# A change to a kernel

A Trainium2 kernel in Tile. Each change is traced through the code before it is run; then its result is given, and at the end why.

## The inputs

From the reference program:

~~~python
D_MODEL = 1024
BATCH = 1
SEQ = 256
DEPTH = 2
CTX_LEN = 256
GRID_W = 64
HEAD_DIM = 64
ROPE_THETA = 10000.0
EPS = 1e-6
Q_BLOCK = 128
N_BRANCH = 4
BRANCH_WIDTH = 256
A_HEADS = 4
A_KV_HEADS = 2
B_HEADS = 4
B_Q_RANK = 256
B_KV_RANK = 128
B_NOPE = 64
B_ROPE = 32
B_V = 64
C_HEADS = 4
C_KV_HEADS = 2
WINDOW = 128
WIN_BLOCK = 128
POOL_WINDOWS = (2, 4, 8, 16)
POOL_GROUPS = 4
POOL_DIM = 64
D_FF = ((8 * D_MODEL + 3 * 256 - 1) // (3 * 256)) * 256
IN_SPLITS = (A_HEADS * HEAD_DIM, A_KV_HEADS * HEAD_DIM, A_KV_HEADS * HEAD_DIM,
             B_Q_RANK, B_KV_RANK, B_ROPE,
             C_HEADS * HEAD_DIM, C_KV_HEADS * HEAD_DIM, C_KV_HEADS * HEAD_DIM,
             POOL_GROUPS * POOL_DIM, N_BRANCH * D_MODEL)
D_IN = sum(IN_SPLITS)
kernel_name = 'hybrid_prefix_diffusion_block'
_drawn_inputs = setup_inputs
def setup_inputs(seed: int = 0) -> dict:
    key = jax.random.key(seed)
    ks = iter(jax.random.split(key, 32))
    f32 = jnp.float32
    L = DEPTH
    def nrm(shape, fan_in):
        return jax.random.normal(next(ks), shape, f32) * fan_in ** -0.5
    def gain(shape, noise=0.02):
        return 1.0 + noise * jax.random.normal(next(ks), shape, f32)
    return {
        'x': jax.random.normal(next(ks), (BATCH, SEQ, D_MODEL), f32),
        'c': jax.random.normal(next(ks), (BATCH, D_MODEL), f32),
        'ctx': jax.random.normal(next(ks), (BATCH, CTX_LEN, D_MODEL), f32),
        'c_ctx': jax.random.normal(next(ks), (D_MODEL,), f32),
        'ada_w': nrm((L, D_MODEL, 6 * D_MODEL), D_MODEL),
        'ada_b': 0.02 * jax.random.normal(next(ks), (L, 6 * D_MODEL), f32),
        'mix_pre_g': gain((L, D_MODEL)),
        'mix_post_g': gain((L, D_MODEL)),
        'ffn_pre_g': gain((L, D_MODEL)),
        'ffn_post_g': gain((L, D_MODEL)),
        'w_in': nrm((L, D_MODEL, D_IN), D_MODEL),
        'a_qn_g': gain((L, HEAD_DIM)),
        'a_kn_g': gain((L, HEAD_DIM)),
        'b_qa_g': gain((L, B_Q_RANK)),
        'b_kva_g': gain((L, B_KV_RANK)),
        'b_w_qb': nrm((L, B_Q_RANK, B_HEADS * (B_NOPE + B_ROPE)), B_Q_RANK),
        'b_w_kvb': nrm((L, B_KV_RANK, B_HEADS * (B_NOPE + B_V)), B_KV_RANK),
        'c_sink': jax.random.normal(next(ks), (L, C_HEADS), f32),
        'd_w_pool': nrm((L, POOL_GROUPS, POOL_DIM, POOL_DIM), POOL_DIM),
        'd_scale': gain((L, POOL_GROUPS * POOL_DIM), 0.1),
        'w_branch': nrm((L, N_BRANCH, BRANCH_WIDTH, D_MODEL), BRANCH_WIDTH),
        'w_out': nrm((L, D_MODEL, D_MODEL), D_MODEL),
        'w_ffn1': nrm((L, D_MODEL, D_FF), D_MODEL),
        'w_ffn3': nrm((L, D_MODEL, D_FF), D_MODEL),
        'w_ffn2': nrm((L, D_FF, D_MODEL), D_FF),
    }
def setup_inputs(seed=0):
    import zlib
    import numpy as np
    out = dict(_drawn_inputs(seed))
    spreads = {}
    factors = {'mix_pre_g': 3.89,
     'mix_post_g': 3.946,
     'ffn_pre_g': 3.545,
     'ffn_post_g': 4.506,
     'a_qn_g': 8.0,
     'a_kn_g': 8.0,
     'b_qa_g': 8.0,
     'b_kva_g': 8.0,
     'c_sink': 8.0}
    for name, (base, spread) in spreads.items():
        noise = np.random.default_rng([zlib.crc32(name.encode()), seed]).standard_normal(out[name].shape)
        drawn = base * np.exp(spread * noise) if base else spread * noise
        out[name] = jnp.asarray(drawn.astype(out[name].dtype))
    for name, factor in factors.items():
        out[name] = (out[name] * factor).astype(out[name].dtype)
    return out
~~~

## The kernel

This version passes the check below. Parts that the changes do not touch are left out, as marked.

~~~python
from contextlib import ExitStack
import numpy as np
import concourse.bass as bass
import concourse.tile as tile
from concourse import mybir
F = mybir.dt.float32
R = mybir.dt.float32r
BF = mybir.dt.bfloat16
AF = mybir.ActivationFunctionType
ALU = mybir.AluOpType
AX = mybir.AxisListType
D = 1024
NK = 8
LAYERS = 2
D_FF = 2816
NF = D_FF // 128
C_QA, C_KA, C_QBA, C_KVBA, C_QC, C_KC, C_U, C_G = 0, 256, 512, 768, 928, 1184, 1440, 1696
EPS = 1e-6
WB = 8
RB = 4
TB = 2
HB = 3
ZT = 2
PN = 0
OF = 2
FB = 28
GB = 4
PB = 2
FZ = (0, 2, 0, 0, 1)
FILL = (2.0, 1.8)
RATE = (0.3, 0.45, 0.9, 1.0)
CUT = (3, 6)
XPOS = (1, 0)
PUMP = ((0, 20, 2.5, 2.5, 7.5, 15), (15, 0, 30, 20, 2.5, 0))
NEG = -1e30
def shape_tables():
    t = np.arange(256)
    row, col = (t // 64).astype(np.float32), (t % 64).astype(np.float32)
    def rope(rot):
        n = rot // 4
        inv = np.float32(10000.0) ** (-np.arange(n, dtype=np.float32) / np.float32(n))
        ang = np.concatenate([row[:, None] * inv, col[:, None] * inv], axis=-1).astype(np.float32)
        c, s = np.cos(ang).astype(np.float32), np.sin(ang).astype(np.float32)
        return np.concatenate([c, c, -s, s], axis=-1)
    def tok(a):
        return np.ascontiguousarray(a.reshape(2, 128, -1).transpose(1, 0, 2))
    r64, r32 = tok(rope(64)), tok(rope(32))
    pool = np.zeros((4, 256, 256), np.float32)
    for g, w in enumerate((2, 4, 8, 16)):
        for i in range(256):
            a, b = max(i - w // 2, 0), min(i + w - w // 2, 256)
# ... lines 52 to 55 left out
    mask = np.zeros((128, 2, 128), np.float32)
    mask[:, 0][i[None, :] > i[:, None]] = NEG
    mask[:, 1][i[None, :] < i[:, None]] = NEG
    return {"rope64": r64, "rope32": r32, "pool": pool, "mask": mask, "ident": np.eye(128, dtype=np.float32)}
class Backbone:
    def __init__(self, tc, ctx, d):
        self.tc, self.nc, self.d = tc, tc.nc, d
        p = lambda name, bufs=1, **k: ctx.enter_context(tc.tile_pool(name=name, bufs=bufs, **k))
# ... lines 64 to 69 left out
        self.psg = p("psg", 4, space=bass.MemoryType.PSUM)
        self.psa = p("psa", 4, space=bass.MemoryType.PSUM)
        self.H = [tuple(self.hp.tile([128, 512], R, tag=f"h{k}{x}", name="h") for x in "hl") for k in range(NK)]
        self.head = {}
    def act(self, out, in_, func=AF.Copy, **k):
        return self.nc.scalar.activation(out, in_, func, **k)
    def tt(self, out, a, b, op):
        return self.nc.vector.tensor_tensor(out=out, in0=a, in1=b, op=op)
    def ts(self, out, a, s1, s2=None, op0=ALU.mult, op1=ALU.add):
        if s2 is None:
            return self.nc.vector.tensor_scalar(out=out, in0=a, scalar1=s1, scalar2=None, op0=op0)
        return self.nc.vector.tensor_scalar(out=out, in0=a, scalar1=s1, scalar2=s2, op0=op0, op1=op1)
    def stt(self, out, a, s, b, op0, op1):
        return self.nc.vector.scalar_tensor_tensor(out=out, in0=a, scalar=s, in1=b, op0=op0, op1=op1)
    def split(self, h, l, src, scale=None):
        if scale is None:
            self.act(h, src)
            self.tt(l, src, h.bitcast(F), ALU.subtract)
        else:
            self.act(h, src, scale=scale)
            self.stt(l, src, scale, h.bitcast(F), ALU.mult, ALU.subtract)
    def sm(self, n, tag):
        return self.small.tile([128, n], F, tag=tag, name=tag)
    def pow_half(self, v, n, tag):
        r = self.sm(n, "r" + tag)
        self.nc.gpsimd.tensor_tensor(out=r, in0=v, in1=self.mhalf[:, 0:n], op=ALU.pow)
        return r
    def rstd(self, ss, n, n_el, tag):
        v = self.sm(n, "v" + tag)
        self.ts(v, ss, 1.0 / n_el, EPS)
        return self.pow_half(v, n, tag)
    def wpair(self):
        return tuple(self.wp.tile([128, 512], R, tag=x, name=x, bufs=WB) for x in ("wh", "wl"))
    def wload(self, src, nk, n, pair=None):
        raw = self.wp.tile([128, 1024], F, tag="raw", name="raw", bufs=RB)
        rv = raw[:, 0:nk * n].rearrange("p (k n) -> p k n", k=nk)
        self.nc.sync.dma_start(rv, src)
        out, step = [], 512 // n
        for k0 in range(0, nk, step):
            m = min(step, nk - k0)
            h, l = (pair or self.wpair)()
            self.split(h[:, 0:m * n], l[:, 0:m * n], rv[:, k0:k0 + m].rearrange("p k n -> p (k n)"))
            out += [(h[:, i * n:(i + 1) * n], l[:, i * n:(i + 1) * n]) for i in range(m)]
            self.tick()
        return out
    def tick(self):
        self.due += self.rate
        while self.due >= 1:
            self.due -= 1
            next(self.bg, None)
    def background(self, g, rate):
        self.bg, self.rate, self.due = g, rate, 0.0
    def wunit(self, w, c0, n, k0=0, nk=NK, pair=None):
        v = w.rearrange("(k p) n -> p k n", p=128)
        out = []
        step = 1024 // n
        for k in range(k0, k0 + nk, step):
            m = min(step, k0 + nk - k)
            out += self.wload(v[:, k:k + m, c0:c0 + n], m, n, pair)
        return out
    def gemm(self, jobs, nk):
        for k in range(nk):
            for ps, lhs, rhs, opens in jobs:
                (ah, al), (bh, bl) = lhs[k], rhs[k]
                mm, last = self.nc.tensor.matmul, k == nk - 1
                mm(ps, ah, bh, start=k == 0 and opens, stop=False, skip_group_check=True)
                mm(ps, ah, bl, start=False, stop=False, skip_group_check=True)
                mm(ps, al, bh, start=False, stop=last, skip_group_check=True)
    def gemm1(self, ps, lhs, rhs):
        self.gemm([(ps, lhs, rhs, True)], len(lhs))
    def tr(self, out, in_):
        k = in_.shape[0]
        self.nc.tensor.transpose(out, in_, self.ident[0:k, 0:k])
    def pg(self):
        return self.psg.tile([128, 512], F, tag="g", name="g")
    def pa(self):
        return self.psa.tile([128, 512], F, tag="a", name="a")
    def setup(self):
        nc, d, c = self.nc, self.d, self.const
        t = lambda shape, name, dt=F: c.tile(shape, dt, name=name, tag=name)
        self.ident = t([128, 128], "ident")
        cin = self.tp.tile([16, 128], F, tag="cin", name="cin")
# ... lines 152 to 155 left out
        ones = self.tp.tile([128, 128], F, tag="ones", name="ones")
# ... lines 157 to 160 left out
        nc.vector.memset(self.mhalf, -0.5)
        ps = self.pa()
        self.tr(ps[:, 0:16], cin)
        th, u = t([128, 16], "silu_t"), t([128, 16], "silu_u")
        self.cs = t([128, 2, 8], "cs")
        self.act(th, ps[:, 0:16], AF.Tanh, scale=0.5)
        self.stt(u, th, 1.0, ps[:, 0:16], ALU.add, ALU.mult)
        self.ts(self.cs.rearrange("p a b -> p (a b)"), u, 0.5)
        nc.vector.reduce_sum(self.quads, self.ident.rearrange("p (q c) -> p c q", q=4), axis=AX.X)
    def vectors(self, l):
        d, c, g = self.d, self.const, self.nc.sync.dma_start
        vin = self.tp.tile([85, 128], F, tag=f"vin{l}", name="vin")
        row = lambda a: a[l].rearrange("(k p) -> k p", p=128)
        at = 0
        for name in ("mix_pre_g", "ffn_pre_g", "ada_b", "d_scale", "b_qa_g", "b_kva_g", "mix_post_g", "ffn_post_g"):
            r = row(d[name])
            g(vin[at:at + r.shape[0]], r)
            at += r.shape[0]
        yield
        ps = self.pa()
        self.tr(ps[:, 0:85], vin)
        col = c.tile([128, 85], F, tag=f"cols{l}", name="cols")
        self.act(col, ps[:, 0:85])
# ... lines 184 to 186 left out
    def tables(self):
        nc, d, c, g = self.nc, self.d, self.const, self.nc.sync.dma_start
        t = lambda shape, name, dt=F: c.tile(shape, dt, name=name, tag=name)
        self.r64, self.r32 = t([128, 2, 128], "r64"), t([128, 2, 64], "r32")
        g(self.r64, d["rope64"])
        g(self.r32, d["rope32"])
        mf = self.tp.tile([128, 2, 128], F, tag="mf", name="mf")
        g(mf, d["mask"])
        self.mask, self.identb = t([128, 2, 128], "mask", BF), t([128, 128], "identb", BF)
        nc.vector.tensor_copy(self.mask, mf)
        nc.vector.tensor_copy(self.identb, self.ident)
    def layer_consts(self, l):
        nc, d, c = self.nc, self.d, self.const
        t = lambda shape, name, dt=F: c.tile(shape, dt, name=name, tag=name)
        g = nc.gpsimd.dma_start
        gk = t([128, 2, 64], "gk")
        g(gk[:, 0], d["a_qn_g"][l].partition_broadcast(128))
        g(gk[:, 1], d["a_kn_g"][l].partition_broadcast(128))
        self.gk = gk
        self.rg = t([128, 2, 2, 128], "rg")
        for tt in range(2):
            self.tt(self.rg[:, tt, :, 0:64], gk, self.r64[:, tt:tt + 1, 0:64].to_broadcast([128, 2, 64]), ALU.mult)
            for a, b in ((0, 32), (32, 0)):
                self.tt(self.rg[:, tt, :, 64 + a:96 + a], gk[:, :, b:b + 32],
                        self.r64[:, tt:tt + 1, 64 + a:96 + a].to_broadcast([128, 2, 32]), ALU.mult)
        self.sink, self.nsink = t([128, 4], "sink"), t([128, 4], "nsink")
        g(self.sink, d["c_sink"][l].partition_broadcast(128))
        self.ts(self.nsink, self.sink, -1.0)
        wpl = t([128, 2, 128], "wpl")
        nc.vector.memset(wpl, 0.0)
        for i in range(4):
            o = 64 * (i % 2)
            g(wpl[o:o + 64, i // 2, o:o + 64], d["d_w_pool"][l, i])
        self.wpl = wpl
    def ada_first(self, load, vec):
        w = self.d["ada_w"][0].rearrange("(k p) n -> p k n", p=128)
        raw = {}
        for h in range(2):
            for k in range(0, NK, 2):
                for j in range(2):
                    t = self.tp.tile([128, 2, 512], F, tag="ada", name="ada", bufs=16)
# ... lines 228 to 233 left out
        for j in range(2):
            for s in range(2):
                self.mod[0, j, s] = self.const.tile([128, NK], F, tag=f"ada0{j}{s}", name="adac")
        def add(j, h, x, y):
            c = slice(4 * h, 4 * h + 4)
            for s in range(2):
                o = self.mod[0, j, s][:, c]
                self.tt(o, x[:, :, s], o if y is None else y[:, c], ALU.add)
        v = self.vsums()
        for h in range(2):
            cut = (CUT[h], 0)
            ps = [self.pg() for j in range(2)]
            acc = [self.ap_.tile([128, 512], F, tag="acc", name="acc", bufs=2) for s in range(2)]
# ... lines 247 to 260 left out
            for j in range(2):
                row = self.tp.tile([128, 512], F, tag="row", name="row", bufs=4)
                self.act(row[0:2], ps[j][0:2])
                x = pv[:, 8 + 8 * j:16 + 8 * j].rearrange("p (k s) -> p k s", s=2)
                for k in range(4):
                    self.tr(x[:, k], row[0:2, k * 128:(k + 1) * 128])
                add(j, h, x, self.cols[0]["ada"][:, NK:2 * NK] if j else None)
            yield
    def vsums(self):
        return self.small.tile([128, 2, 32], F, tag="vsum", name="vsum", bufs=2)
    def ada_step(self, acc, raw, s, k, first):
        if k == 0:
            first(acc, raw, self.cs[:, s, 0:1])
        else:
            self.stt(acc, raw, self.cs[:, s, k:k + 1], acc, ALU.mult, ALU.add)
    def quad_sums(self, v, acc, tr):
        self.nc.vector.transpose(tr, acc)
        self.nc.vector.reduce_sum(v, tr.rearrange("p (a b) -> p a b", b=32), axis=AX.X)
    def fold_quads(self, ps, v):
        n = v.shape[1] * v.shape[2] // 4
        for i in range(4):
            self.nc.tensor.matmul(ps[32 * i:32 * i + 32, 0:n], self.quads,
                                  v.rearrange("p s (k i) -> p i s k", i=4)[:, i], start=True, stop=True)
    def ada_cols(self, l, j, streams):
        out = {s: self.const.tile([128, NK], F, tag=f"ada{l}{j}{s}", name="adac") for s in streams}
# ... lines 286 to 288 left out
        def load(h, k):
            raw = self.wp.tile([128, 1024], F, tag="raw", name="araw", bufs=RB)
            c = slice(j * D + h * 512, j * D + h * 512 + 512)
            self.nc.sync.dma_start(raw.rearrange("p (k n) -> p k n", k=2), w[:, k:k + 2, c])
            return raw
        pairs = [(h, k) for h in range(2) for k in range(0, NK, 2)][1:]
        ahead = load(0, 0)
        yield
        for h in range(2):
            acc = {s: self.ap_.tile([128, 512], F, tag="acc", name="acc", bufs=2) for s in streams}
            for k in range(NK):
                if k % 2 == 0:
                    raw = ahead
                x = raw[:, k % 2 * 512:k % 2 * 512 + 512]
                for s in streams:
                    self.ada_step(acc[s], x, s, k, lambda o, x, c: self.act(o, x, scale=c))
                if k % 2 and pairs:
                    ahead = load(*pairs.pop(0))
                if k < NK - 1:
                    yield
            for i, s in enumerate(streams):
                self.quad_sums(v[:, s, 16 * h:16 * h + 16], acc[s], raw[:, i * 512:i * 512 + 512])
            yield
        yield
        ps = self.pa()
        self.fold_quads(ps, v[:, streams[0]:streams[-1] + 1])
        for i, s in enumerate(streams):
            self.tt(out[s], ps[:, 8 * i:8 * i + 8], self.cols[l]["ada"][:, j * NK:j * NK + 8], ALU.add)
    def ab(self, l, which, s, cs=(slice(0, NK),)):
        o = {"mix": 0, "ffn": 3}[which]
        sc = self.mod[l, o + 1, s]
        for c in cs:
            self.stt(sc[:, c], sc[:, c], 1.0, self.cols[l][which][:, c], ALU.add, ALU.mult)
        return sc, self.mod[l, o, s]
    def gate_rows(self, l, which, streams, bank):
        out = {}
        j, post = {"mix": (2, "mixp"), "ffn": (5, "ffnp")}[which]
        for s in streams:
            g = out[s] = self.tp.tile([128, D], F, tag="G", name="G", bufs=2)
            col = self.mod[l, j, s]
            self.tt(col, col, self.cols[l][post], ALU.mult)
            parts = [self.small.tile([128, NK], dt, tag="gc" + n, name="gc" + n) for dt, n in ((R, "h"), (R, "l"))]
            self.split(parts[0], parts[1], col)
            for h in range(2):
                ps = bank()
                for i, p in enumerate(parts):
                    dg = self.wp.tile([128, 512], R, tag="wl" if i else "wh", name="dg", bufs=WB)
                    for k in range(4):
                        o, c = dg[:, k * 128:(k + 1) * 128], p[:, 4 * h + k:4 * h + k + 1].bitcast(F)
                        if i:
                            self.act(o, self.ident, scale=c)
                        else:
                            self.ts(o, self.ident, c)
                    self.nc.tensor.matmul(ps, self.onesr, dg, start=i == 0, stop=i == 1)
                self.act(g[:, h * 512:h * 512 + 512], ps)
        return out
    def normed(self, x, ss, out):
        v = self.sm(1, "vn")
        self.ts(v, ss[:, 0:1], ss[:, 1:2], EPS, ALU.add, ALU.add)
        r = self.pow_half(v, 1, "n")
        for h in range(2):
            c = slice(h * 512, h * 512 + 512)
            self.ts(out[:, c], x[:, c], r)
    def turn_in(self, t, x, pss, ks):
        for k in ks:
            if k not in pss:
                pss[k] = self.pa()
            for i in range(2):
                o = i * 256 + t * 128
                self.tr(pss[k][:, o:o + 128], x[:, (k + i) * 128:(k + i + 1) * 128])
    def modulated(self, s, pss, ab, h):
        a, b = ab
        c = slice(s * 256, s * 256 + 256)
        for k, ps in pss.items():
            for i in range(2):
                t = self.tp.tile([128, 256], F, tag="hm", name="hm", bufs=HB)
                src = ps[:, i * 256:(i + 1) * 256]
                sc, bi = a[:, k + i:k + i + 1], b[:, k + i:k + i + 1]
                if i:
                    self.ts(t, src, sc, bi)
                else:
                    self.act(t, src, AF.Identity, scale=sc, bias=bi)
                self.split(h[k + i][0][:, c], h[k + i][1][:, c], t)
    def squares(self, x, junk, tag="ssn"):
        ss = self.sm(2, tag)
        for h in range(2):
            c = slice(h * 512, h * 512 + 512)
            self.act(junk[:, c], x[:, c], AF.Square, scale=1 / 32, accum_out=ss[:, h:h + 1])
        return ss
    def postnorm(self, u, ssp, x, square=True):
        v = self.sm(1, "vp")
        self.ts(v, ssp[:, 0:1], ssp[:, 1:2], EPS, ALU.add, ALU.add)
        r = self.pow_half(v, 1, "p")
        ss = self.sm(2, "ssn")
        for h in range(2):
            c = slice(h * 512, h * 512 + 512)
            self.stt(x[:, c], u[:, c], r, x[:, c], ALU.mult, ALU.add)
            if square:
                self.act(u[:, c], x[:, c], AF.Square, scale=1 / 32, accum_out=ss[:, h:h + 1])
        return ss
    def cols_of(self, h, c):
        return [(a[:, c], b[:, c]) for a, b in h]
    def tok(self, s, t):
        return slice(s * 256 + t * 128, s * 256 + t * 128 + 128)
    def group(self):
        return self.qp.tile([128, 5, 512], R, tag="grp", name="grp", bufs=GB)
    def tok_gemm(self, h, w, n, order, nk):
        out = {}
        for grp in order:
            jobs = []
            for s in grp:
                ps = self.pg()
                for t in range(2):
                    out[s, t] = ps[:, 256 * t:256 * t + n]
                    jobs.append((out[s, t], self.cols_of(h, self.tok(s, t)), w, t == 0))
            self.gemm(jobs, nk)
        return out
    def wide_gemm(self, h, w, nk, tiles, bank):
        pss = {k: bank() for k in tiles}
        self.gemm([(ps, self.cols_of(h, self.tok(*k)), w, True) for k, ps in pss.items()], nk)
        return pss
    def last_gemm(self, h, w, nk, tiles, evac, chain, turn):
        for i, k in enumerate(tiles):
            ps = self.pg()
            self.gemm([(ps, self.cols_of(h, self.tok(*k)), w, True)], nk)
            evac(1, {k: ps})
            chain(k)
            if 0 < i < 3:
                turn(tiles[i - 1])
        return [lambda k=k: turn(k) for k in tiles[min(2, len(tiles) - 1):]]
    def z_unit(self, l, c0, n, hs, streams):
        w = self.wunit(self.d["w_in"][l], c0, n)
        return self.tok_gemm(hs, w, n, [streams], NK).items()
    def put_v(self, grps, s, t, ps):
        o = (2 * s + t) * 128
        for g, grp in enumerate(grps):
            v = grp[:, 4, o:o + 128]
            self.split(v[:, 0:64], v[:, 64:128], ps[:, g])
    def z_gqa(self, l, kind, cq, hs, qs):
        zq = {(s, t): self.qp.tile([128, 6, 64], F, tag="zq", name="zq", bufs=4) for s in (0, 1) for t in range(2)}
        for (s, t), ps in self.head.pop("q", None) or self.z_unit(l, cq, 256, hs, qs):
            self.act(zq[s, t][:, 0:4].rearrange("p a b -> p (a b)"), ps)
        yield FZ[3]
# ... lines 432 to 434 left out
        for (s, t), ps in self.z_unit(l, cq + 256, 256, hs, (0, 1)):
            z = zq[s, t]
            self.act(z[:, 4:6].rearrange("p a b -> p (a b)"), ps[:, 0:128])
            self.put_v(grps, s, t, ps[:, 128:256].rearrange("p (g d) -> p g d", g=2))
            h0 = 0 if s in qs else 4
            zz = z[:, h0:6]
            n = 6 - h0
            if kind == "A":
                sq = self.qp.tile([128, 6, 64], F, tag="zt", name="zsq", bufs=ZT)
                self.tt(sq[:, 0:n], zz, zz, ALU.mult)
                ss = self.sm(8, "ssq")
                self.nc.vector.reduce_sum(ss[:, 0:n], sq[:, 0:n], axis=AX.X)
                r = self.rstd(ss[:, 0:n], n, 64, "q")
                self.tt(zz, zz, r.unsqueeze(2).to_broadcast([128, n, 64]), ALU.mult)
                if s == 1:
                    for a, b, j in ((h0, 4, 0), (4, 6, 1)):
                        if b > a:
                            self.tt(z[:, a:b], z[:, a:b], self.gk[:, j:j + 1].to_broadcast([128, b - a, 64]), ALU.mult)
            if s == 0:
                parts = ((0, 4, self.rg[:, t, 0:1]), (4, 6, self.rg[:, t, 1:2])) if kind == "A" else ((0, 6, self.r64[:, t:t + 1]),)
                self.rope(z, parts, 64)
            yield FZ[4]
# ... lines 457 to 459 left out
        pss = {}
# ... lines 461 to 476 left out
    def rope(self, z, parts, n):
        h = n // 2
        t2 = self.qp.tile([128, 6, 64], F, tag="zt", name="zt", bufs=ZT)
        for a, b, tab in parts:
            w = b - a
            bc = lambda x, m: x.to_broadcast([128, w, m])
            self.tt(t2[:, a:b, 0:h], z[:, a:b, h:n], bc(tab[:, :, n:n + h], h), ALU.mult)
            self.tt(t2[:, a:b, h:n], z[:, a:b, 0:h], bc(tab[:, :, n + h:2 * n], h), ALU.mult)
            self.tt(z[:, a:b, 0:n], z[:, a:b, 0:n], bc(tab[:, :, 0:n], n), ALU.mult)
        a, b = parts[0][0], parts[-1][1]
        self.tt(z[:, a:b, 0:n], z[:, a:b, 0:n], t2[:, a:b, 0:n], ALU.add)
    def scores(self, kind, grp, a, qc, kc):
        if kind == "B":
            q = lambda i: grp[0:96, i, qc]
            k = lambda i: grp[0:96, 2 + i, kc]
            return [(q(0), k(0)), (q(0), k(1)), (q(1), k(0))]
        return [(grp[:, a, qc], grp[:, 2, kc]), (grp[:, a, qc], grp[:, 3, kc])]
    def soft(self, kind, grp, a, head, s, qt):
        nc = self.nc
        scale = 96 ** -0.5 if kind == "B" else 0.125
        kc = slice(256, 512) if s else slice(0, 512)
        nk = kc.stop - kc.start
        ps = self.pa()
# ... lines 500 to 512 left out
        p = self.qp.tile([128, 512], F, tag="p", name="p", bufs=PB)[:, 0:nk]
# ... lines 514 to 526 left out
    def attend(self, kind, heads, ot, streams):
# ... lines 528 to 530 left out
        def turn(u, p):
            i, s, qt = u
            nkt = p.shape[1] // 128
            if qt == 0:
                self.pt = [self.qp.tile([128, 4, 256], R, tag=n, name=n, bufs=2) for n in ("pth", "ptl")]
            ps = self.pa()
            for k in range(nkt):
                self.tr(ps[:, k * 128:(k + 1) * 128], p[:, k * 128:(k + 1) * 128])
            w = slice(qt * 128, qt * 128 + 128)
            self.split(self.pt[0][:, 0:nkt, w], self.pt[1][:, 0:nkt, w], ps[:, 0:nkt * 128].rearrange("p (k q) -> p k q", q=128))
            return self.pt
        def values(u, pt):
# ... lines 543 to 552 left out
            if e == 0:
                f[s] = self.qp.tile([128, 256], F, tag="of", name="of", bufs=OF)
# ... lines 555 to 560 left out
        ps = {}
# ... lines 562 to 577 left out
    def o_tiles(self):
        return [self.qp.tile([128, 2, 512], R, tag="o", name="o", bufs=4) for _ in range(2)]
    def z_mla(self, l, hs, qs):
# ... lines 581 to 586 left out
        raw = self.wp.tile([128, 1024], F, tag="raw", name="raw", bufs=RB)
# ... lines 588 to 594 left out
        raw = self.wp.tile([128, 1024], F, tag="raw", name="raw", bufs=RB)
# ... lines 596 to 601 left out
        kvl = self.qp.tile([128, 512], R, tag="kvl", name="kvl")
        qT = [(qT4[:, 0], qT4[:, 1]), (qT4[:, 2], qT4[:, 3]), (qT4[:, 4], kvl)]
        def latents(ps, s, t, parts):
            m = len(parts)
            ss = self.sm(2, "ssl")
            for i, (o, n, _, _) in enumerate(parts):
                sq = self.qp.tile([128, 256], F, tag="zt", name="lsq", bufs=ZT)
# ... lines 609 to 613 left out
            for i, (o, n, slot, gains) in enumerate(parts):
                y = self.qp.tile([128, 256], F, tag="of", name="zl", bufs=OF)
# ... lines 616 to 622 left out
        pss = {(s, t): self.pg() for s in both for t in range(2)}
# ... lines 624 to 627 left out
        for (s, t), ps in pss.items():
            latents(ps, s, t, [(256, 128, 2, cols["kva"])] + ([(0, 256, 0, cols["qa"])] if s in qs else []))
            z = zr[s, t] = self.qp.tile([128, 5, 32], F, tag="zr", name="zr", bufs=4)
# ... lines 631 to 644 left out
        self.mla = wq, wk, lat, zr
    def qk_mla(self, pair, qs):
        wq, wk, lat, zr = self.mla
        grps = [self.group() for _ in range(2)]
# ... lines 649 to 668 left out
        ps = self.pa()
# ... lines 670 to 675 left out
    def z_pool(self, l, hs, streams):
        band = self.qp.tile([128, 5, 512], F, tag="grp", name="band", bufs=GB)
        bv = band.rearrange("p a b -> p (a b)")[:, 0:2048].rearrange("p (g t n) -> p g t n", g=4, t=2)
        self.nc.gpsimd.dma_start(bv, self.d["pool"])
        u = {}
        for (s, t), ps in self.head.pop("u", None) or self.tok_gemm(hs, self.first_w, 256, [streams], NK).items():
            u[s, t] = self.qp.tile([128, 256], F, tag="zq", name="u", bufs=4)
            self.act(u[s, t], ps)
        self.u = u, bv
    def pool(self, l, streams, ot):
        nc = self.nc
        u, bv = self.u
        for s in streams:
            c = slice(s * 256, s * 256 + 256)
            for pair in range(2):
# ... lines 691 to 696 left out
                pm = self.qp.tile([128, 256], F, tag="of", name="pm", bufs=OF)
# ... lines 698 to 701 left out
    def gates(self, l, b, hs, streams, ot, m, first, mT):
        n = 256 * len(streams)
        ns = [(x[:, 0:n], y[:, 0:n]) for x, y in hs]
        on = [(ot[0][:, k, 0:n], ot[1][:, k, 0:n]) for k in range(2)]
        fs = lambda w, f: [(x[:, f * 128:f * 128 + 128], y[:, f * 128:f * 128 + 128]) for x, y in w]
        for cb in range(4):
# ... lines 708 to 712 left out
            for f in range(2):
                th.append(self.qp.tile([128, 512], F, tag="th", name="th", bufs=TB)[:, 0:n])
# ... lines 715 to 730 left out
    def mixer(self, l, xs, hs, streams):
        tc = self.tc
        with ExitStack() as st:
            self.qp = self.tp = st.enter_context(tc.tile_pool(name=f"mix{l}", bufs=1))
            ots = {}
            n = 256 * len(streams)
            m, mT = [], []
            def fill():
                for j, (b, name) in enumerate(((3, "D"), (0, "A"), (1, "B"), (2, "C"))):
                    while name not in done:
                        yield None
                    if not m:
                        t = [self.mp.tile([128, D], F, tag="m", name="m", bufs=4) for _ in range(NK * n // D)]
                        m.extend(t[f * n // D][:, f * n % D:f * n % D + n] for f in range(NK))
                    if j == 3:
                        mT.extend(self.H)
                    yield from self.gates(l, b, hs, streams, ots[name], m, j == 0, mT if j == 3 else None)
                    spent.add(name)
            done, spent, gen, left = set(), set(), fill(), [0.0]
            def run(main):
                for t in main:
                    left[0] += t
                    while left[0] > 0:
                        c = next(gen)
                        if c is None:
                            break
                        left[0] -= c
            def o_tiles(after):
                while after not in spent:
                    left[0] -= next(gen)
                return self.o_tiles()
            def drain(g):
                for _ in g:
                    pass
            def heads(grps, hs_):
                return [(grps[h // 2], h % 2, h) for h in hs_]
            def pump(t):
                run([t])
            P = PUMP[l]
# ... lines 770 to 773 left out
            self.pool(l, streams, ots["D"])
            done.add("D")
            pump(P[0])
            mla = self.z_mla(l, hs, streams)
# ... lines 778 to 781 left out
            pump(P[2])
            self.rate = RATE[1]
            run(self.attend("A", heads(ga, range(4)), ots["A"], streams))
            done.add("A")
            b0 = self.qk_mla(0, streams)
            pump(P[3])
# ... lines 788 to 792 left out
            run(self.attend("B", b1, ots["B"], streams))
            done.add("B")
            gc = self.qk_gqa(streams)
            pump(P[5])
            ots["C"] = o_tiles("A")
            run(self.attend("C", heads(gc, range(4)), ots["C"], streams))
            done.add("C")
            self.rate = RATE[2]
            drain(gen)
        with ExitStack() as st:
            self.tp = st.enter_context(tc.tile_pool(name=f"out{l}", bufs=1))
            while (l, 3, 0) not in self.mod:
                next(self.bg)
            g1 = self.gate_rows(l, "mix", streams, self.pg)
            tiles = [(s, t) for s in streams for t in range(2)]
            ys = {k: self.tp.tile([128, D], F, tag="y", name="y", bufs=4) for k in tiles}
            ssp = {k: self.sm(2, "sspp") for k in tiles}
            tps = {s: {} for s in streams}
            def evac(cb, pss):
                c = slice(cb * 512, cb * 512 + 512)
                for k, ps in pss.items():
                    sq = self.tp.tile([128, 512], F, tag="sq2", name="sq2", bufs=2)
                    self.act(sq, ps, AF.Square, scale=1 / 32, accum_out=ssp[k][:, cb:cb + 1])
                    self.tt(ys[k][:, c], ps, g1[k[0]][:, c], ALU.mult)
            def chain(k):
                x = xs[k[0]][k[1]]
                self.normed(x, self.postnorm(ys[k], ssp[k], x), ys[k])
            def turn(k):
                s, t = k
                self.turn_in(t, ys[k], tps[s], range(0, NK, 2))
                if t == 1:
                    self.modulated(s, tps[s], ab2[s], self.H)
            pair = lambda: tuple(self.tp.tile([128, 512], R, tag="o" + x, name="o" + x, bufs=NK) for x in "hl")
            evac(0, self.wide_gemm(mT, self.wunit(self.d["w_out"][l], 0, 512), NK, tiles, self.pa))
            w = self.wunit(self.d["w_out"][l], 512, 512, pair=pair)
            drain(self.bg)
            ab2 = {s: self.ab(l, "ffn", s) for s in streams}
            if l == 0:
                for s in streams:
                    xs[s] = self.load_x(s)
            left = self.last_gemm(mT, w, NK, tiles, evac, chain, turn)
            self.ffn_head(l, streams, left)
    def ffn_head(self, l, streams, left):
        if len(streams) == 1:
            left.pop(0)()
            return
        us = [self.wunit(self.d[n][l], 0, 256) for n in ("w_ffn1", "w_ffn3")]
        pss = [[self.pg() for _ in range(2)] for _ in us]
        for s in streams:
            c = slice(s * 256, s * 256 + 256)
            for w, ps in zip(us, pss):
                self.gemm([(ps[f][:, c], self.cols_of(w, slice(f * 128, f * 128 + 128)), self.cols_of(self.H, c), s == 0)
                           for f in range(2)], NK)
                if left:
                    left.pop(0)()
        self.head["ffn"] = pss
    def mixer_head(self, l, streams, left):
        for x, c in (("u", C_U), ("q", C_QA)):
            self.head[x] = self.z_unit(l, c, 256, self.H, streams)
            if left:
                left.pop(0)()
    def load_x(self, s, queue=None):
        src = self.d["ctx" if s else "x"][0]
        out = []
        for t in range(2):
            x = self.mp.tile([128, D], F, tag="m", name="x", bufs=4)
            (queue or self.nc.gpsimd).dma_start(x, src[t * 128:(t + 1) * 128])
            out.append(x)
        return out
    def ffn(self, l, xs, streams, after, turn, then, square=True):
        tc = self.tc
        n = 256 * len(streams)
        w1, w3, w2 = self.d["w_ffn1"][l], self.d["w_ffn3"][l], self.d["w_ffn2"][l]
        st = ExitStack()
        fp = self.tp = st.enter_context(tc.tile_pool(name=f"ffn{l}", bufs=1))
        g2 = None
        tiles = [(s, t) for s in streams for t in range(2)]
        ys = {k: fp.tile([128, D], F, tag="y", name="y", bufs=4) for k in tiles}
        ssp = {k: self.sm(2, "sspp") for k in tiles}
        hn = self.cols_of(self.H, slice(0, n))
        fs = lambda w, f: [(x[:, f * 128:f * 128 + 128], y[:, f * 128:f * 128 + 128]) for x, y in w]
        pair = lambda: tuple(fp.tile([128, 512], R, tag="G2", name="g2", bufs=FB) for _ in range(2))
        head = self.head.pop("ffn", None)
        half = NF // 2
        for f0 in (0, half):
            G = []
            for fb in range(f0, f0 + half, 2):
                nf = min(2, f0 + half - fb)
                for j, w in enumerate((w1, w3)):
                    if fb == 0 and head:
                        ps = head[j]
                    else:
                        wu = self.wunit(w, fb * 128, nf * 128)
                        ps = [self.pg()[:, 0:n] for _ in range(nf)]
                        self.gemm([(ps[f], fs(wu, f), hn, True) for f in range(nf)], NK)
                    if w is w1:
                        ths = []
                        for f in range(nf):
                            th = fp.tile([128, 512], F, tag="th", name="th", bufs=TB)[:, 0:n]
                            self.act(th, ps[f], AF.Tanh, scale=0.5)
                            self.stt(th, th, 1.0, ps[f], ALU.add, ALU.mult)
                            ths.append(th)
                for f in range(nf):
                    self.stt(ths[f], ths[f], 0.5, ps[f], ALU.mult, ALU.mult)
                    gh, gl = (x[:, 0:n] for x in pair())
                    self.split(gh, gl, ths[f])
                    G.append((gh, gl))
                if g2 is None and f0:
                    g2 = self.gate_rows(l, "ffn", streams, self.pa)
            def evac(cb, pss):
                c = slice(cb * 512, cb * 512 + 512)
                for k, ps in pss.items():
                    y = ys[k][:, c]
                    if f0 == 0:
                        self.act(y, ps)
                    else:
                        self.tt(y, ps, y, ALU.add)
                        sq = fp.tile([128, 512], F, tag="sq2", name="sq2", bufs=2)
                        self.act(sq, y, AF.Square, scale=1 / 32, accum_out=ssp[k][:, cb:cb + 1])
                        self.tt(y, y, g2[k[0]][:, c], ALU.mult)
            for cb in range(1 if f0 else 2):
                evac(cb, self.wide_gemm(G, self.wunit(w2, cb * 512, 512, f0, half), half, tiles, self.pg if cb else self.pa))
        spare = [self.wpair] * WB + [pair] * (half - WB)
        w = self.wunit(w2, 512, 512, half, half, pair=lambda: spare.pop(0)())
        for _ in self.bg:
            pass
        def chain(k):
            after(k, ys[k], self.postnorm(ys[k], ssp[k], xs[k[0]][k[1]], square))
        then(self.last_gemm(G, w, half, tiles, evac, chain, lambda k: turn(k, ys[k])))
        st.close()
    def run(self):
        tc = self.tc
        self.mod = {}
        xs, both = {}, (0, 1)
        def ada_all(l, js, streams):
            for j in js:
                yield from self.ada_cols(l, j, streams)
        self.background(iter(()), 0)
        with tc.tile_pool(name="start", bufs=1) as self.tp:
            self.setup()
            self.cols = {}
            vec = [self.vectors(l) for l in range(LAYERS)]
            tmp = {s: [self.tp.tile([128, D], F, tag="xs", name="xs", bufs=4) for _ in range(2)] for s in both}
            first = self.ada_first(lambda: xs.update({s: self.load_x(s, self.nc.sync) for s in both}), vec[0])
            next(first)
            for s in both:
# ... lines 939 to 941 left out
            for h in range(2):
                for s in both:
                    ab = self.ab(0, "mix", s, (slice(4 * h, 4 * h + 4),))
                    pss = {}
                    for t in range(2):
                        self.turn_in(t, tmp[s][t], pss, (4 * h, 4 * h + 2))
                    self.modulated(s, pss, ab, self.H)
                if not h:
                    self.first_w = self.wunit(self.d["w_in"][0], C_U, 256)
            self.tables()
            self.layer_consts(0)
            for _ in vec[1]:
                pass
        self.background(ada_all(0, (2, 3, 4), both), RATE[0])
        self.mixer(0, xs, self.H, both)
        tps = {s: {} for s in both}
        def after(k, y, ss):
            self.normed(xs[k[0]][k[1]], ss, y)
        def turn(k, y):
            s, t = k
            self.turn_in(t, y, tps[s], range(0, NK, 2))
            if t == 1:
                self.modulated(s, tps[s], self.ab(1, "mix", s), self.H)
        def steps():
            yield from ada_all(0, (5,), both)
            yield from ada_all(1, (0, 1), both)
            yield from ada_all(1, (2, 3, 4), (0,))
        self.background(steps(), RATE[3])
        self.ffn(0, xs, both, after, turn, lambda left: self.mixer_head(1, (0,), left))
        self.layer_consts(1)
        self.mixer(1, xs, self.H, (0,))
        self.background(ada_all(1, (5,), (0,)), RATE[3])
        def store(k, y, ss):
            s, t = k
            for h in range(2):
                c = slice(h * 512, h * 512 + 512)
                self.nc.sync.dma_start(self.d["out"][0, t * 128:(t + 1) * 128, c], xs[s][t][:, c])
        self.ffn(1, xs, (0,), store, lambda k, y: None, lambda left: None, square=False)
_INS = ['x', 'c', 'ctx', 'c_ctx', 'ada_w', 'ada_b', 'mix_pre_g', 'mix_post_g', 'ffn_pre_g', 'ffn_post_g',
        'w_in', 'a_qn_g', 'a_kn_g', 'b_qa_g', 'b_kva_g', 'b_w_qb', 'b_w_kvb', 'c_sink', 'd_w_pool', 'd_scale',
        'w_branch', 'w_out', 'w_ffn1', 'w_ffn3', 'w_ffn2']
def build(shapes):
    import concourse.bacc as bacc
    nc = bacc.Bacc("TRN2", target_bir_lowering=False, num_devices=1)
    d = {n: nc.dram_tensor(f"in_{n}_dram", s, F, kind="ExternalInput").ap() for n, s in shapes.items()}
    d["out"] = nc.dram_tensor("out_0_dram", (1, 256, D), F, kind="ExternalOutput").ap()
    with tile.TileContext(nc) as tc, ExitStack() as ctx:
        Backbone(tc, ctx, d).run()
    return nc
def kernel(**inputs):
    from concourse.bass_utils import run_bass_kernel_spmd
    arrays = {n: np.ascontiguousarray(inputs[n]) for n in _INS}
    arrays.update(shape_tables())
    nc = build({n: a.shape for n, a in arrays.items()})
    r = run_bass_kernel_spmd(nc, [{f"in_{n}_dram": a for n, a in arrays.items()}], core_ids=[0])
    return r.results[0]["out_0_dram"]
~~~

## The check

Each version is built for the chip and then run in the instruction-level simulator with its race detector on. The run must end, and the outputs must be finite and agree with the reference within bounds. A version can fail by a data race, a semaphore race, a deadlock, NaN or inf, wrong values, a read of memory that it has not written, or a refusal by the build. The simulator fills memory that was never written with NaN and refuses most reads of bytes that still belong to an earlier tile. Tile gives a tile its slot at its first write; tiles of one tag take their slots in the order in which the code first writes them, while other ready work may be reordered; a deadlock over slots is found when the kernel is built.

## Change 1, to the kernel above

~~~diff
--- before.py
+++ after.py
@@ -356,13 +356,13 @@
             for i in range(2):
                 o = i * 256 + t * 128
                 self.tr(pss[k][:, o:o + 128], x[:, (k + i) * 128:(k + i + 1) * 128])
-    def modulated(self, s, pss, ab, h):
+    def modulated(self, s, pss, ab, h, tok=slice(0, 256)):
         a, b = ab
-        c = slice(s * 256, s * 256 + 256)
+        c = slice(s * 256 + tok.start, s * 256 + tok.stop)
         for k, ps in pss.items():
             for i in range(2):
-                t = self.tp.tile([128, 256], F, tag="hm", name="hm", bufs=HB)
-                src = ps[:, i * 256:(i + 1) * 256]
+                t = self.tp.tile([128, 256], F, tag="hm", name="hm", bufs=HB)[:, tok]
+                src = ps[:, i * 256 + tok.start:i * 256 + tok.stop]
                 sc, bi = a[:, k + i:k + i + 1], b[:, k + i:k + i + 1]
                 if i:
                     self.ts(t, src, sc, bi)
@@ -820,22 +820,49 @@
             def turn(k):
                 s, t = k
                 self.turn_in(t, ys[k], tps[s], range(0, NK, 2))
-                if t == 1:
+                if len(streams) == 1:
+                    self.modulated(s, tps[s], ab2[s], self.H, slice(t * 128, t * 128 + 128))
+                elif t == 1:
                     self.modulated(s, tps[s], ab2[s], self.H)
             pair = lambda: tuple(self.tp.tile([128, 512], R, tag="o" + x, name="o" + x, bufs=NK) for x in "hl")
-            evac(0, self.wide_gemm(mT, self.wunit(self.d["w_out"][l], 0, 512), NK, tiles, self.pa))
-            w = self.wunit(self.d["w_out"][l], 512, 512, pair=pair)
+            wo = self.d["w_out"][l]
+            if l == 0:
+                evac(0, self.wide_gemm(mT, self.wunit(wo, 0, 512), NK, tiles, self.pa))
+                w = self.wunit(wo, 512, 512, pair=pair)
+            else:
+                ws = [[], []]
+                for k in range(0, NK, 2):
+                    for cb in range(2):
+                        ws[cb] += self.wunit(wo, cb * 512, 512, k, 2, self.wpair if k < 4 else pair)
             drain(self.bg)
             ab2 = {s: self.ab(l, "ffn", s) for s in streams}
             if l == 0:
                 for s in streams:
                     xs[s] = self.load_x(s)
-            left = self.last_gemm(mT, w, NK, tiles, evac, chain, turn)
-            self.ffn_head(l, streams, left)
+                self.ffn_head(l, streams, self.last_gemm(mT, w, NK, tiles, evac, chain, turn))
+            else:
+                for t in range(2):
+                    pss = [self.pg() for _ in range(2)]
+                    lhs = self.cols_of(mT, self.tok(0, t))
+                    self.gemm([(pss[cb], lhs, ws[cb], True) for cb in range(2)], NK)
+                    for cb in range(2):
+                        evac(cb, {(0, t): pss[cb]})
+                    chain((0, t))
+                self.tok_head(l, turn, pair)
+    def tok_head(self, l, turn, pair):
+        ws = [self.wunit(self.d["w_ffn1"][l], 0, 512), self.wunit(self.d["w_ffn3"][l], 0, 512, pair=pair)]
+        turn((0, 0))
+        out = []
+        for t in range(2):
+            out.append([])
+            for w in ws:
+                ps = self.pg()
+                self.gemm1(ps, self.cols_of(self.H, self.tok(0, t)), w)
+                out[t].append(ps)
+            if t == 0:
+                turn((0, 1))
+        self.head["tok"] = out
     def ffn_head(self, l, streams, left):
-        if len(streams) == 1:
-            left.pop(0)()
-            return
         us = [self.wunit(self.d[n][l], 0, 256) for n in ("w_ffn1", "w_ffn3")]
         pss = [[self.pg() for _ in range(2)] for _ in us]
         for s in streams:
@@ -874,9 +901,26 @@
         pair = lambda: tuple(fp.tile([128, 512], R, tag="G2", name="g2", bufs=FB) for _ in range(2))
         head = self.head.pop("ffn", None)
         half = NF // 2
+        tok = []
+        for t, (a, b) in enumerate(self.head.pop("tok", ())):
+            th = fp.tile([128, 512], F, tag="th", name="th", bufs=TB)
+            self.act(th, a, AF.Tanh, scale=0.5)
+            self.stt(th, th, 1.0, a, ALU.add, ALU.mult)
+            self.stt(th, th, 0.5, b, ALU.mult, ALU.mult)
+            tok.append(th)
+        def turn_tok():
+            gs = [[x.rearrange("p (f n) -> p f n", f=2) for x in pair()] for _ in range(2)]
+            for t, th in enumerate(tok):
+                ps = self.pa()
+                c = slice(t * 128, t * 128 + 128)
+                for f in range(4):
+                    self.tr(ps[:, f * 128:(f + 1) * 128], th[:, f * 128:(f + 1) * 128])
+                for i, (gh, gl) in enumerate(gs):
+                    self.split(gh[:, :, c], gl[:, :, c], ps[:, i * 256:i * 256 + 256].rearrange("p (f n) -> p f n", f=2))
+            return [(gh[:, f], gl[:, f]) for gh, gl in gs for f in range(2)]
         for f0 in (0, half):
             G = []
-            for fb in range(f0, f0 + half, 2):
+            for fb in range(4 if tok and not f0 else f0, f0 + half, 2):
                 nf = min(2, f0 + half - fb)
                 for j, w in enumerate((w1, w3)):
                     if fb == 0 and head:
@@ -885,6 +929,8 @@
                         wu = self.wunit(w, fb * 128, nf * 128)
                         ps = [self.pg()[:, 0:n] for _ in range(nf)]
                         self.gemm([(ps[f], fs(wu, f), hn, True) for f in range(nf)], NK)
+                    if tok and not G:
+                        G += turn_tok()
                     if w is w1:
                         ths = []
                         for f in range(nf):
~~~

### Trace

1. The hunks in order.
 - `modulated` gains `tok=slice(0, 256)`. It touches columns of `h`, the tag `hm` (HB=3) and the source columns of the psa banks.
 - `turn` in `mixer`: with one stream, `modulated` runs per 128-token half.
 - `w_out`: layer 1 loads both column blocks into `ws`, using tags `wh`/`wl` (WB=8) and `oh`/`ol` (NK=8). The gemm then runs per token tile on two `pg` banks.
 - `tok_head` is new: 512 columns of each of `w_ffn1` and `w_ffn3`, four `pg` banks, stored in `self.head["tok"]`.
 - `ffn_head` loses its one-stream branch.
 - `ffn`: list `tok` of `th` tiles (TB=2), `turn_tok` (psa banks, tag `G2` with FB=28), a changed start for `fb`, and a call guarded by `if tok and not G`.

2. `modulated`. With t=0, `tok`=0:128, so c=0:128 and the source is `i * 256 + 0` to `i * 256 + 128`. `turn_in` wrote `o = i * 256 + t * 128`, the same 128 columns. With t=1 the range is 128:256 on both sides. The default gives the old slices. The temporary is sliced to the same columns, so every read byte is written by `act` or `ts` before `split` reads it.

3. Could the t=1 transposes disturb columns read for t=0? They go to the same bank but to disjoint columns, and nothing accumulates. The accesses lie within one PSUM tensor, where Tile orders any same-bank pair on two engines. The t=0 data is consumed by the first `modulated`, issued before `turn((0, 1))`.

4. `ws` slots. `wunit(wo, cb*512, 512, k, 2, ...)` has step 2, so it makes one `wload` with nk=2, n=512. The raw view is 1024 wide, and `step = 512 // n` = 1 gives two pairs. k=0 and 2 over two cb give 8 `wpair` pairs, equal to WB. k=4 and 6 give 8 `pair` pairs, equal to NK. All 16 can be live together. `gate_rows` used `wh`/`wl` earlier, and its matmuls do not wait on `ws`, so those slots come free. Each `ws[cb]` ends with 8 entries in k order.

5. The two gemms per token tile. `pss` holds 2 banks for t=0 and 2 for t=1, within the 4 of `psg`. `evac(cb, {(0, t): pss[cb]})` fills both halves of `ys` and both columns of `ssp` before `chain`. `mT` is `self.H`, later overwritten by `modulated`. Both token tiles' gemms are issued before `tok_head` starts writing H, so the write-after-read edges point forward.

6. `tok_head`. `w_ffn1` takes the 8 `wpair` slots again and `w_ffn3` the 8 `oh`/`ol` slots, after their w_out readers. `turn((0, 0))` takes four psa banks, kept for `turn((0, 1))` and then released. The four `pg` outputs need the slots of step 5, which are freed by `evac`. Each gemm is lhsT = H token columns [128,128] against rhs [128,512], so the output is exactly one 2 KiB bank. For t=0 only H columns 0:128 are read, which the first half-`modulated` wrote. No cycle appears here.

7. `ffn` opening, layer 1. `enumerate(self.head.pop("tok", ()))` yields two items. Each allocates one `th`, so both of the TB=2 slots are occupied. `self.act(th, a, ...)` and two `stt` read one PSUM tensor each, with `th` in SBUF, which is legal. Layer 0 has no "tok", so its `tok` is empty and its path is unchanged.

8. First half, f0=0: `range(4, 11, 2)` gives fb=4, 6, 8, 10 with nf=2, 2, 2, 1, hence 7 features. At fb=4, j=0, G is empty and `G += turn_tok()` adds 2 gs × 2 f = 4 entries. At j=1 G is non-empty, so there is no second call. The total is 11 = half. The transposes of `tok[0]` and `tok[1]` precede the new `th` tiles of fb=4 in code order, which would let the two slots pass on, provided these are their last readers.

9. Are these the last readers? The outer loop body begins `G = []` for f0=11 too. `tok` is never cleared and still holds two tiles. The start expression tests f0 (`4 if tok and not f0 else f0`), so fb runs 11, 13, ..., 21. The guard `if tok and not G` does not test f0. At fb=11, j=0, G is empty, so `turn_tok()` is called again and `self.tr(ps[:, ...], th[:, ...])` reads the same two `th` tiles. They therefore have accessors in the second half.

10. What that does to the slots of tag `th`. A tile's release depends on all of its accessors, so both slots stay held until the second call's transposes. The third `th` tile is the one of fb=4, f=0, first written by `self.act(th, ps[f], AF.Tanh, scale=0.5)`. It needs one of those slots, so it waits for the second-half transposes.

11. Can those transposes be moved ahead by the scheduler? Their output is `ps = self.pa()`, tag `a`. Earlier in code order for the same tag stand the banks of `evac(0, self.wide_gemm(G, ..., self.pa))` for f0=0. Tiles of one tag are first written in code order, so the second call's bank cannot be written before that wide gemm has first written its banks.
 - For each tile k the wide gemm starts with k=0, whose operand exists, so the first write of its bank for (0,0) could occur early.
 - The bank for (0,1) likewise gets its first write at k=0 of the interleaved jobs.
 First writes alone may therefore not close the cycle.

12. Correction to step 11: find what does close it. Weights for this wide gemm come from `self.wunit(w2, 0, 512, f0, half)` with the default `wpair`: 11 pairs from 8 slots of `wh`/`wl`. They come after the `wunit` loads for fb=6, 8, 10 in the same tags. Those weights are freed only by gemms into `pg` banks. At fb=4 the w1 gemm fills 2 banks and the w3 gemm 2 more, all 4 of `psg`. The w1 banks are read by `stt(th, th, 1.0, ps[f], ...)` and the w3 banks by `stt(ths[f], ths[f], 0.5, ps[f], ...)`, both requiring the blocked `th`. At fb=6 the w1 gemm then has no bank. Its 256-column weight units take 4 pairs (8 k blocks, 2 per pair), w3's 4 more, filling the 8 slots. Those of fb=8 cannot be written, nor can the w2 weights behind them. The wide gemm cannot start, its psa banks are never first written, and the second transposes cannot run. The cycle is closed: `th` of fb=4 → transposes of f0=11 → psa order → wide gemm → `wh`/`wl` → `pg` → `th` of fb=4.

13. What if the slots had allowed it? G in the second half would hold 4+11=15 entries while `gemm(..., half)` reads entries 0 to 10. Features 0-3 would meet weights for 11-14, giving wrong values. This fault lies behind the hang.

14. Space: `oh`/`ol`, `th`, `G2` and `hm` keep their counts and shapes, so no pool grows. The left-out lines of `gates` and `attend` do not bear on the ffn loop, which is fully printed.

15. Weighing. Steps 2 to 8 hold up. The repeated `turn_tok()` at f0=11 is certain from printed lines and keeps both `th` slots from being released before they are needed. The forecast is a slot deadlock, found when the kernel is built, with wrong values next in rank if scheduling somehow escaped it.

Verdict before the run: it deadlocks (chance of passing: 3 in 100).

### Result

The version deadlocked.

~~~text
DeadlockException: Deadlock detected!
Tile th_12511 (needed by I-12512, InstActivation from kernel.py::75) is waiting for a slot of tag 'th' (without tag= or offset=, a tile's tag is its name) of pool 'ffn1' (bufs=2); all of that tag's slots are held by th_12401, th_12405.
Tile g_12636 (needed by I-12638, InstMatmult from kernel.py::135) is waiting for a slot of tag 'g' (without tag= or offset=, a tile's tag is its name) of pool 'psg' (bufs=4); all of that tag's slots are held by g_12439, g_12440, g_12545, g_12546.
Tile wh_12782 (needed by I-12784, InstActivation from kernel.py::75) is waiting for a slot of tag 'wh' (without tag= or offset=, a tile's tag is its name) of pool 'w' (bufs=8); all of that tag's slots are held by wh_12607, wh_12616, wh_12624, wh_12631, wh_12694, wh_12701, wh_12708, wh_12715.
Tile raw_12945 (needed by I-12946, InstDMACopy from kernel.py::106) is waiting for a slot of tag 'raw' (without tag= or offset=, a tile's tag is its name) of pool 'w' (bufs=4); all of that tag's slots are held by raw_12780, raw_12793, raw_12865, raw_12875.
If the tiles on a line above must be live at the same time, raise bufs= for their tag or give some of them another tag.
  line 1041, in kernel: nc = build({n: a.shape for n, a in arrays.items()})
  line 1034, in build: with tile.TileContext(nc) as tc, ExitStack() as ctx:
~~~

## Trying a fix

Steps 9 and 10 found it: `if tok and not G:` also fires at f0=11, so th_12401 and th_12405, the two `tok` tiles, hold both slots that th_12511 needs; step 12 covers tags `g` and `wh`. The guard must test `f0`, as the `fb` range does.

~~~diff
--- before.py
+++ after.py
@@ -930,5 +930,5 @@
                         ps = [self.pg()[:, 0:n] for _ in range(nf)]
                         self.gemm([(ps[f], fs(wu, f), hn, True) for f in range(nf)], NK)
-                    if tok and not G:
+                    if tok and not f0 and not G:
                         G += turn_tok()
                     if w is w1:
~~~

The only `turn_tok()` call is now at fb=4, before that block's `th` tiles, so both slots pass on. Each half collects 11 features: 4+7, then 11, which also removes the surplus of step 13. Tag `G2` needs 4+14=18 tiles in the first half and 22+6=28 in the second, within FB. What remains is a fault hidden by the build failure, in the per-token path of `tok_head` or in the psa order; the printed lines show none. Chance of passing: 91 in 100.

The patched version passed the check.

The pass confirms that `not f0` in the guard removes this deadlock and that no fault the check finds is left; the patched version was not run on a chip. The patch cures the fault and gives up no overlap and no part of the change. In the cause, "both slots that th_12511 needs" is loose to the point of error: it needs one, and both were held.

## Why change 1 failed

The deciding rule is Tile's: a tile's slot is released only after all of its accessors, including one that a later trip of an outer loop adds. Before the change every `th` tile of the ffn was made and last read inside one `fb` block, so no reader stood in the other half and two slots were enough.

On a chip. The build stops while the instructions are being ordered, so no program exists and nothing reaches a chip.

The trace in hindsight. The forecast of a deadlock was right. Steps 9, 10 and 12 decided it. The message lists the held slots of tags `th`, `g` and `wh`, and the `raw` slots held behind them; the link through psa order is read from the code and not printed. Step 11's doubt whether first writes alone close the cycle was taken up by step 12. The second fault of step 13, surplus entries in `G`, was never run; the patched version lacks it through the same `not f0`.

To carry over. When a one-time step inside a loop is guarded by a list that the outer loop resets, count how often it fires over all outer trips. Each extra firing is a late reader that keeps its input tiles' slots held, so compare it with the next tile of that tag.
